# A change to a kernel

A Trainium2 kernel in raw Bass. Each change is traced through the code before it is run; then its result is given, and at the end why.

## The inputs

From the reference program:

~~~python
D_MODEL = 1024
BATCH = 1
SEQ = 512
DEPTH = 1
LRU_WIDTH = D_MODEL * 5 // 4
LRU_HEADS = 10
LRU_HEAD_DIM = LRU_WIDTH // LRU_HEADS
LRU_C = 8.0
LRU_CONV = 4
POOL_WIDTH = D_MODEL
POOL_WINDOWS = (2, 4, 8, 16)
POOL_GROUPS = len(POOL_WINDOWS)
POOL_GROUP_DIM = POOL_WIDTH // POOL_GROUPS
N_BRANCHES = 2
IN_WIDTH = LRU_WIDTH + POOL_WIDTH + N_BRANCHES * D_MODEL
D_FF = D_MODEL * 11 // 4
FFN_CONV = 3
RMS_EPS = 1e-6
SSM_WIDTH = 512
SSM_GROUP = 16
SSM_GROUPS = SSM_WIDTH // SSM_GROUP
SSM_STATE = 64
ATT_HEADS = 8
ATT_HEAD_DIM = 64
ATT_WIDTH = ATT_HEADS * ATT_HEAD_DIM
KV_LATENT = 128
IDX_HEADS = 4
IDX_HEAD_DIM = 64
TOPK_MAX = 256
Q_BLOCK = 128
FFN_HIDDEN = ((-(-8 * D_MODEL // 3) + 255) // 256) * 256
IN_SIZES = (SSM_WIDTH, ATT_WIDTH, KV_LATENT, IDX_HEADS * IDX_HEAD_DIM, IDX_HEAD_DIM, IDX_HEADS, D_MODEL, D_MODEL)
D_IN = sum(IN_SIZES)
EPS = 1e-6
_drawn_inputs = setup_inputs
def setup_inputs(seed=0):
    out = dict(first_inputs(seed))
    for name, value in second_inputs(seed + 1).items():
        if name != "x":
            out[name + "_2"] = value
    return out
def setup_inputs(seed=0):
    import zlib
    import numpy as np
    out = dict(_drawn_inputs(seed))
    spreads = {}
    factors = {'b_gate': 8.0,
     'ba_f': 8.0,
     'bx_f': 8.0,
     'ba_b': 8.0,
     'bx_b': 8.0,
     'b_pool': 8.0,
     'conv_f_b': 7.528,
     'b_mod_2': 5.779,
     'norm1_g_2': 8.0,
     'ssm_a_re_2': 64.0,
     'ssm_a_im_2': 64.0,
     'ssm_log_dt_2': 64.0,
     'ssm_b_re_2': 64.0,
     'ssm_b_im_2': 64.0,
     'ssm_c_re_2': 64.0,
     'ssm_c_im_2': 64.0,
     'b_ssm_glu_2': 46.898,
     'kv_norm_g_2': 8.0,
     'idx_k_norm_g_2': 8.0,
     'norm2_g_2': 3.892}
    for name, (base, spread) in spreads.items():
        noise = np.random.default_rng([zlib.crc32(name.encode()), seed]).standard_normal(out[name].shape)
        drawn = base * np.exp(spread * noise) if base else spread * noise
        out[name] = jnp.asarray(drawn.astype(out[name].dtype))
    for name, factor in factors.items():
        out[name] = (out[name] * factor).astype(out[name].dtype)
    return out
~~~

## The kernel

This version passes the check below. Parts that the changes do not touch are left out, as marked.

~~~python
from contextlib import ExitStack
import numpy as np
import concourse.bass as bass
from concourse import mybir
F32 = mybir.dt.float32
F32R = mybir.dt.float32r
ALU = mybir.AluOpType
ACT = mybir.ActivationFunctionType
S = 512
UB = 8
NRAW = 3
NHL = 3
LOOK = 2
NBLK = 1976
NUNIT = NBLK // UB
EPS = 1e-6
NEG = -3.0e38
BIG = 1.0e30
NBANK = 8
VECS = [
    ("g_mix", 8), ("b_gate", 16), ("conv_a_w", 40), ("conv_a_b", 10),
    ("ba_f", 10), ("bx_f", 10), ("ba_b", 10), ("bx_b", 10), ("lam_f", 10), ("lam_b", 10),
    ("b_pool", 8), ("pool_scale", 8), ("g_ffn", 8), ("conv_f_w", 132), ("conv_f_b", 44),
    ("g_final", 8), ("c_2", 8), ("b_mod_2", 48), ("norm1_g_2", 8), ("ssm_a_re_2", 16),
    ("ssm_a_im_2", 16), ("ssm_log_dt_2", 16), ("ssm_d_2", 4), ("b_ssm_glu_2", 16),
    ("kv_norm_g_2", 1), ("idx_k_norm_g_2", 1), ("norm2_g_2", 8), ("final_g_2", 8),
]
VOFF = {}
NV = 0
# ... lines 30 to 32 left out
SMALL = [("t0", 20), ("t1", 20), ("t2", 20), ("t3", 20), ("half8", 20), ("neg8", 20), ("mag", 16),
# ... lines 34 to 37 left out
SOFF = {}
# ... lines 39 to 43 left out
MIX = []
# ... lines 45 to 62 left out
FIRST_IN = [("w_in", 0), ("w_in", 10), ("w_in", 1), ("w_in", 11)]
FIRST_UP = [("w_up", 0), ("w_up", 22), ("w_up", 1), ("w_up", 23)]
FIRST_IN_2 = [("w_in_2", 0), ("w_in_2", 1), ("w_in_2", 2), ("w_in_2", 3)]
FIRST_FFN_2 = [("w_ffn_gate_2", 0), ("w_ffn_up_2", 0), ("w_ffn_gate_2", 1), ("w_ffn_up_2", 1)]
UP_STEPS = (0, 0, 1, 1, 0, 1) + (0, 1, 1, 0, 1) * 3 + (0,)
MOD_FROM = 3
ORDER = (
# ... lines 70 to 73 left out
ROOTS = [1, 2, 3, "ki", "ck", 5, 6]
class Book:
    def __init__(self):
        self.events, self.gone, self.home, self.before, self.real = {}, {}, {}, {}, False
    def note(self, name, event):
        if self.real:
            assert self.events[name] == event, name
        else:
            assert name not in self.events, name
            self.events[name] = event
    def free(self, name, event):
        if not self.real:
            self.gone.setdefault(name, []).append(event)
    def at(self, *name):
        return self.events[name] if self.real else self.events.get(name, (None, 0))
    def freed(self, *name):
        most = {}
        for b in self.before[name]:
            for sem, n in self.gone[b] if self.real else self.gone.get(b, ()):
                if n > most.get(id(sem), (sem, 0))[1]:
                    most[id(sem)] = (sem, n)
        return list(most.values())
class Sig:
    def __init__(self, book, sem, by=1):
        self.book, self.sem, self.by, self.n = book, sem, by, 0
    def tick(self, name=None, *freed):
        self.n += self.by
        if name:
            self.book.note(name, (self.sem, self.n))
        self.release(*freed)
        return self.sem, self.by
    def note(self, *name):
        self.book.note(name, (self.sem, self.n))
    def release(self, *freed):
        for f in freed:
            self.book.free(f, (self.sem, self.n))
    def now(self):
        return self.sem, self.n
class Eng:
    def __init__(self, eng):
        self.eng, self.seen = eng, {}
    def wait_ge(self, *events):
        for sem, value in events:
            if value > self.seen.get(id(sem), 0):
                self.seen[id(sem)] = value
                self.eng.wait_ge(sem, value)
class Counting:
    def done(self, *args, **kw):
        return self
    then_inc = wait_ge = matmul = transpose = activation = preload_act_table = dma_start = done
    tensor_tensor = tensor_scalar = scalar_tensor_tensor = tensor_tensor_scan = tensor_copy = done
    reciprocal = memset = max = match_replace = tensor_tensor_reduce = done
class Units:
    def __init__(self):
        self.blocks, self.next = 0, 0
    def due(self, n):
        out = []
        for b in range(self.blocks, self.blocks + n):
            if b % UB == 0:
                out += range(self.next, min(b // UB + LOOK + 1, NUNIT))
                self.next = max(self.next, min(b // UB + LOOK + 1, NUNIT))
        self.blocks += n
        return out
    def ahead(self):
        u = -(-self.blocks // UB)
        last = min(u + NHL, self.blocks // UB + NHL, NUNIT)
        out = list(range(self.next, last))
        self.next = max(self.next, last)
        return out
class Kit:
    def __init__(self, nc, top, x_d, w_d, mod_d, vec_d, cst_d, inv_d, ssm_d, uk_d, spill_d, tab_d,
                 out_d):
        self.nc = nc
        self.x_d, self.w_d, self.mod_d, self.vec_d, self.cst_d, self.inv_d = (
            x_d, w_d, mod_d, vec_d, cst_d, inv_d)
        self.ssm_d, self.uk_d, self.spill_d, self.tab_d, self.out_d = (
            ssm_d, uk_d, spill_d, tab_d, out_d)
        self.plan = []
        self.book = book = Book()
        self.at, self.freed = book.at, book.freed
        def sig(name, by=1):
            s = Sig(book, top.enter_context(nc.semaphore(name)), by)
            self.sigs.append(s)
            return s
        self.sigs = []
        self.pe_done, self.act_done = sig("pe_done"), sig("act_done")
        self.dve_done, self.pool_done = sig("dve_done"), sig("pool_done")
        self.w_hi, self.w_lo = sig("w_hi"), sig("w_lo")
        self.raw_in = [sig(f"raw_in{i}", 16) for i in range(NRAW)]
        self.mod_in = [sig(f"mod_in{i}", 16) for i in range(2)]
        self.x_in = [sig(f"x_in{i}", 16) for i in range(8)]
        self.vec_in, self.ident_in, self.tri_in, self.inv_in = (
            sig(n, 16) for n in ("vec_in", "ident_in", "tri_in", "inv_in"))
        self.ssm_in, self.uk_in, self.ki_in = (sig(n, 16) for n in ("ssm_in", "uk_in", "ki_in"))
        self.tab_out = sig("tab_out", 16)
        self.tab_in = [sig(f"tab_in{i}", 16) for i in range(3)]
        self.gate_io = [sig(f"gate_io{i}", 16) for i in range(16)]
        self.y_out = [sig(f"y_out{i}", 16) for i in range(2)]
        def sb(name, shape, dt=F32):
            return top.enter_context(nc.sbuf_tensor(name, shape, dt))
        self.banks = [top.enter_context(nc.psum_tensor(f"ps{i}", [128, S], F32))[:, :]
                      for i in range(NBANK)]
        self.raw = sb("raw", [128, NRAW, UB * 128])
        self.whi = sb("whi", [128, NHL, UB * 128], F32R)
        self.wlo = sb("wlo", [128, NHL, UB * 128], F32R)
        self.vec = sb("vec", [128, NV])
        self.cst = sb("cst", [128, 3, 128])
        self.sml = sb("sml", [128, 900])
        self.ident, self.ones, self.tri = (self.cst[:, i, :] for i in range(3))
        self.base = (nc.sbuf_base + 31) // 32 * 32
        self.slots = (nc.sbuf_usable_end - self.base) // (4 * S)
        self.made = {}
        self.bank = {}
    def vc(self, name, j=0, n=1):
        return self.vec[:, VOFF[name] + j:VOFF[name] + j + n]
    def sm(self, name, j=0, n=1):
        return self.sml[:, SOFF[name] + j:SOFF[name] + j + n]
    def place(self, i, n):
        if (i, n) not in self.made:
            self.made[i, n] = [self.nc.alloc_sbuf_tensor_at(
                f"pl_{k}{i}_{n}", [128, n * S], t, offset=self.base + 4 * S * i)[:, :]
                for k, t in (("f", F32), ("r", F32R))]
        return self.made[i, n]
    def sb(self, *name):
        return self.place(*self.book.home[name])[0]
    def sr(self, *name):
        return self.place(*self.book.home[name])[1]
    def ps(self, *name):
        return self.banks[self.bank[name]]
def layout(k):
    home, before = k.book.home, k.book.before
    free = [(i, None) for i in range(k.slots)]
    def put(name, i, n, old):
        assert name not in home, name
        home[name] = (i, n)
        before[name] = [o for o in dict.fromkeys(old) if o is not None]
    def take(*name):
        i, old = free.pop(0)
        put(name, i, 1, [old])
    def run(names, n):
        have = dict(free)
        i = next(i for i in sorted(have) if all(i + j in have for j in range(n)))
        free[:] = [f for f in free if not i <= f[0] < i + n]
        if len(names) == 1:
            put(names[0], i, n, [have[i + j] for j in range(n)])
        else:
            for j, name in enumerate(names):
                put(name, i + j, 1, [have[i + j]])
    def give(*name):
        i, n = home[name]
        free.extend((i + j, name) for j in range(n))
    def pair(*name):
        take(*name, "hi")
        take(*name, "lo")
    def give_pair(*name):
        give(*name, "hi")
        give(*name, "lo")
    def squares(n, m, keep=0):
        take("sq", n, m)
        if m != keep:
            give("sq", n, m)
    def rows(n):
        give("sq", n, 0)
        take("diag", n)
        give("diag", n)
    def normed(n, pairs):
        run([(pairs, m, h) for m in range(8) for h in ("hi", "lo")], 16)
        for m in range(8):
            take("nf", n, m)
            give("nf", n, m)
# ... lines 244 to 303 left out
    def constants():
        for _ in range(8):
            yield
        run([("trig",)], 2)
        take("tq", 0)
        take("tq", 1)
        yield
        run([("tabw",)], 2)
        for _ in range(16):
            yield
        for n in (("tabw",), ("tq", 0), ("tq", 1), ("trig",)):
            give(*n)
    consts = constants()
    for _ in range(8):
        next(consts)
    def glu_1(j):
        give("up", 22 + j)
        pair("act1", j)
        give("up", j)
    for j in range(22):
        take("up", j)
        if j:
            glu_1(j - 1)
        take("up", 22 + j)
        for _ in range(UP_STEPS[j]):
            next(consts, None)
    glu_1(21)
    for m in range(8):
        give_pair("h2", m)
    run([("ssm",)], 6)
    run([("uk",)], 2)
    for m in range(8):
        squares("g", m)
        squares(3, m)
# ... lines 338 to 359 left out
        def outputs(s):
            give("q1", s)
            give("q3", s)
            if s % 4 == 3:
                pair("ys", s // 4)
                give("xs", s // 4)
# ... lines 366 to 428 left out
        def scores(hh):
            for t in (3, 2, 1, 0):
                take("fs", hh, t)
                if t in (2, 0):
                    yield
# ... lines 434 to 452 left out
    def gates():
        for g in range(16):
            for _ in range(3):
                yield
            take("gate", g)
            give("gate", g)
            yield
    def glu():
        for m in range(8):
            take("sg", m)
            take("side", m)
            for _ in range(3):
                yield
            give("sg", m)
            yield
# ... lines 468 to 500 left out
def tensor_engine(k, T):
    at, sb, sr, done = k.at, k.sb, k.sr, k.pe_done
    matmul, transpose = T.eng.matmul, T.eng.transpose
    free = [(i, None) for i in range(NBANK - 1)]
    ready = set()
    k.plan.clear()
    def take(*tile):
        i, old = free.pop(0)
        k.bank[tile] = i
        k.book.before[tile] = [old] if old else []
        T.wait_ge(*k.freed(*tile))
        return k.banks[i]
    def give(*tile):
        free.append((k.bank[tile], tile))
    def block(tile, kk, pair, out, start, stop):
        u, j = divmod(len(k.plan), UB)
        k.plan.append((tile[0], kk, tile[1]))
        c = slice(128 * j, 128 * j + 128)
        wh, wl = k.whi[:, u % NHL, c], k.wlo[:, u % NHL, c]
        if j == 0:
            T.wait_ge(at("w_lo", u))
        T.wait_ge(at(pair, kk, "hi"))
        matmul(out, wh, sr(pair, kk, "hi"), start=start, stop=False)
        matmul(out, wl, sr(pair, kk, "hi"), start=False, stop=False)
        T.wait_ge(at(pair, kk, "lo"))
        mm = matmul(out, wh, sr(pair, kk, "lo"), start=False, stop=stop)
        if stop or j == UB - 1:
            mm.then_inc(*done.tick(tile if stop else None))
        if j == UB - 1:
            done.note("unit", u)
    def tile(w, m, ks, pair):
        if (w, m) in ready:
            return
        out = take(w, m)
        for kk in ks:
            block((w, m), kk, pair, out, kk == ks[0], kk == ks[-1])
        give(w, m)
    def first(tiles, pair):
        outs = []
        for kk in range(8):
            for n, t in enumerate(tiles):
                if kk == 0:
                    outs.append(take(*t))
                block(t, kk, pair, outs[n], kk == 0, kk == 7)
        for t in tiles:
            give(*t)
            ready.add(t)
    def squares_sum(norms, rows=128):
        b = take("sums", norms[0])
        for n in norms:
            T.wait_ge(at("sq_sum", n))
        T.wait_ge(at("ones"))
        for i, n in enumerate(norms):
            for t in range(4):
                c = 4 * i + t
                mm = matmul(b[:, c:c + 1], sb("sq", n, 0)[0:rows, 128 * t:128 * t + 128],
                            k.ones[0:rows, 0:1], start=True, stop=True)
        mm.then_inc(*done.tick(("sums", norms[0]), *[("sq", n, 0) for n in norms]))
        give("sums", norms[0])
    def to_rows(n):
        b = take("rows", n)
        T.wait_ge(at("diag", n))
        matmul(b, k.ones, sb("diag", n), start=True, stop=True).then_inc(
            *done.tick(("rows", n), ("diag", n)))
        give("rows", n)
# ... lines 566 to 598 left out
    def mod_sum(j):
        T.wait_ge(at("mod_acc", 8 * j + 7))
        for q in range(8):
            mm = matmul(k.banks[7][:, 8 * j + q:8 * j + q + 1],
                        sb("macc")[:, 128 * q:128 * q + 128], k.ones[:, 0:1],
                        start=True, stop=True)
        mm.then_inc(*done.tick(("mod_sum", j)))
    k.bank["mod_sum",] = 7
    steps = 0
    def mod_step():
        nonlocal steps
        if steps and steps % 8 == 0:
            mod_sum(steps // 8 - 1)
        steps += 1
# ... lines 613 to 623 left out
    def turn_b(c):
        b = take("s5_turn", c)
        T.wait_ge(at("s5_b"))
        for j in range(4):
            mm = transpose(b[:, 128 * j:128 * j + 128],
                           k.ssm[:, c, 4 * j:4 * j + 4, :].rearrange("p s n -> p (s n)"), k.ident)
        mm.then_inc(*done.tick(("s5_turn", c)))
        give("s5_turn", c)
# ... lines 632 to 731 left out
        def latent(hh):
            rows = slice(64 * (hh % 2), 64 * (hh % 2) + 64)
            b = take("ql_ps", hh)
            T.wait_ge(at("qt", hh // 2), at("uk"))
            matmul(b, k.uk[rows, 0, 128 * (hh // 2):128 * (hh // 2) + 128],
                   sb("qt", hh // 2)[rows], start=True, stop=True).then_inc(
                *done.tick(("ql_ps", hh), *([("qt", hh // 2)] if hh % 2 else [])))
            give("ql_ps", hh)
        def scores(hh):
            for t in (3, 2, 1, 0):
                b = take("sc", hh, t)
                T.wait_ge(at("ql", hh), at("ck"))
                matmul(b[:, 0:128 * (t + 1)], sb("ql", hh)[:, 128 * t:128 * t + 128],
                       sb("ck")[:, 0:128 * (t + 1)], start=True, stop=True).then_inc(
                    *done.tick(("sc", hh, t), *([("ql", hh)] if t == 0 else [])))
                if t in (2, 0):
                    give("sc", hh, t + 1)
                    give("sc", hh, t)
                    yield
# ... lines 751 to 786 left out
    def gates():
        for g in range(16):
            b = take("w_in_2", 12 + g)
            for i in range(8):
                block(("w_in_2", 12 + g), i, "u", b, i == 0, i == 7)
                if i in (1, 3, 5):
                    yield
            give("w_in_2", 12 + g)
            yield
    def glu():
        for m in range(8):
            bs = [take("w_ssm_glu_2", 8 + m), take("w_ssm_glu_2", m)]
            for b, o in zip(bs, (8 + m, m)):
                for i in range(4):
                    block(("w_ssm_glu_2", o), i, "ys", b, i == 0, i == 3)
                    if i == 1:
                        yield
                give("w_ssm_glu_2", o)
                yield
# ... lines 806 to 816 left out
    squares_sum([5])
    to_rows(5)
    first(FIRST_FFN_2, "h5")
    for j in range(22):
        tile("w_ffn_gate_2", j, range(8), "h5")
        tile("w_ffn_up_2", j, range(8), "h5")
    done.release(*[("h5", i, h) for i in range(8) for h in ("hi", "lo")])
    for m in range(8):
        tile("w_ffn_down_2", m, range(22), "act2")
    squares_sum([6])
    to_rows(6)
    assert len(k.plan) == NBLK
def scalar_engine(k, A):
    at, sb, sr, ps, freed, vc, sm, done = k.at, k.sb, k.sr, k.ps, k.freed, k.vc, k.sm, k.act_done
    act = A.eng.activation
    units = Units()
    def halves(due):
        for u in due:
            A.wait_ge(at("raw", u))
            if u >= NHL:
                A.wait_ge(at("unit", u - NHL))
            act(k.whi[:, u % NHL, :], k.raw[:, u % NRAW, :], ACT.Copy).then_inc(
                *k.w_hi.tick(("w_hi", u)))
    def weights(n):
        halves(units.due(n))
    def square(n, m, src, made, scale=1.0, last=False):
        if last:
            A.eng.preload_act_table(ACT.Sqrt)
        A.wait_ge(at(*made), *freed("sq", n, m))
        act(sb("sq", n, m), src, ACT.Square, scale=scale).then_inc(*done.tick(("sq", n, m)))
    def root(n, width):
        A.wait_ge(at("sums", n))
        act(sm("r", 4 * ROOTS.index(n), 4), ps("sums", n)[:, 0:4], ACT.Sqrt, bias=EPS,
            scale=1.0 / width).then_inc(*done.tick(("root", n), ("sums", n)))
    def rounded(pair, m, src, made):
        A.wait_ge(at(*made), *freed(pair, m, "hi"))
        act(sr(pair, m, "hi"), src, ACT.Copy).then_inc(*done.tick((pair, m, "hi")))
    def normed(n, pair, shift=None):
        halves(units.ahead())
        for m in range(8):
            A.wait_ge(at("nf", n, m), *freed(pair, m, "hi"))
            if shift:
                act(sr(pair, m, "hi"), sb("nf", n, m), ACT.Identity, bias=shift(m)).then_inc(
                    *done.tick((pair, m, "hi")))
            else:
                act(sr(pair, m, "hi"), sb("nf", n, m), ACT.Copy).then_inc(
                    *done.tick((pair, m, "hi")))
        weights(32)
    for m in range(4):
        A.eng.dma_start(sb("x0", m), k.x_d[m]).then_inc(*k.x_in[m].tick(("x0", m)))
    for m in range(8):
        square(1, m, sb("x0", m), ("x0", m), last=m == 7)
    A.wait_ge(at("vec"), at("ident"), at("tri"))
    root(1, 1024)
# ... lines 871 to 874 left out
    def gate_a(m):
        weights(8)
        A.wait_ge(at("w_in", 18 + m), *freed("ga", m))
        act(sb("ga", m), ps("w_in", 18 + m), ACT.Sigmoid, bias=vc("b_gate", m)).then_inc(
            *done.tick(("ga", m), ("w_in", 18 + m)))
    for kind, i in MIX:
        if kind == "ga":
            gate_a(i)
        elif kind == "pool":
# ... lines 884 to 886 left out
            A.wait_ge(at("w_in", 10 + i), at("pl_zero", i))
            act(sb("pl", i)[:, w // 2:w // 2 + S], ps("w_in", 10 + i), ACT.Copy).then_inc(
                *done.tick(("pl_in", i), ("w_in", 10 + i)))
        elif kind == "lru_in":
# ... lines 891 to 893 left out
            act(sb("xa", i), ps("w_in", i), ACT.Identity, bias=vc("conv_a_b", i),
                scale=vc("conv_a_w", 20 + i)).then_inc(*done.tick(("xa_tap", i)))
        elif kind == "lru":
            weights(4)
# ... lines 898 to 902 left out
            for d in range(2):
                A.wait_ge(at("rr", d, i), at("lam"), *freed("th", d, i))
                act(sb("th", d, i), sb("rr", d, i), ACT.Tanh,
                    scale=sm("half8", 10 * d + i)).then_inc(*done.tick(("th", d, i)))
            for d in range(2):
                A.wait_ge(at("th", d, i))
                act(sb("rr", d, i), sb("rr", d, i), ACT.Exp,
                    scale=sm("neg8", 10 * d + i)).then_inc(*done.tick(("decay", d, i)))
            for d in range(2):
                A.wait_ge(at("th", d, i))
# ... lines 913 to 922 left out
    def constants():
        act(sm("dt", 0, 16), vc("ssm_log_dt_2", 0, 16), ACT.Exp).then_inc(*done.tick(("s5_dt",)))
        yield
        yield
        A.wait_ge(at("s5_decay"))
        act(sm("mag", 0, 16), sm("ang", 0, 16), ACT.Exp).then_inc(*done.tick(("s5_mag",)))
        yield
        yield
        A.wait_ge(at("s5_angles"))
        act(sm("ps", 0, 16), sm("rr", 0, 16), ACT.Sin).then_inc(*done.tick(("s5_sin",)))
        act(sm("pc", 0, 16), sm("kk", 0, 16), ACT.Sin).then_inc(*done.tick(("s5_cos",)))
        yield
# ... lines 935 to 945 left out
    act(sm("cond", 0, 8), vc("c_2", 0, 8), ACT.Silu).then_inc(*done.tick(("cond",)))
    def up(j):
        if j not in (0, 1, 22, 23):
            weights(8)
        A.wait_ge(at("w_up", j), *freed("up", j))
        act(sb("up", j), ps("w_up", j), ACT.Identity, bias=vc("conv_f_b", j),
            scale=vc("conv_f_w", 44 + j)).then_inc(*done.tick(("up_tap", j)))
    def gelu(j):
        A.wait_ge(at("up", j))
        act(sb("up", j), sb("up", j), ACT.Gelu_apprx_tanh).then_inc(*done.tick(("gelu", j)))
    for j in range(22):
        up(j)
# ... lines 958 to 961 left out
    for m in range(8):
# ... lines 963 to 965 left out
        if m == 5:
            for c in range(2):
                A.wait_ge(at("s5_turn", c), *freed("ssm"))
                act(k.bt[:, c].rearrange("p j n -> p (j n)"), ps("s5_turn", c),
                    ACT.Copy).then_inc(*done.tick(("s5_bt", c), ("s5_turn", c)))
    root(3, 1024)
    A.wait_ge(at("mean2"))
    act(sm("r2", 0, 4), sm("r2", 0, 4), ACT.Sqrt, bias=EPS, scale=1.0 / 1024).then_inc(
        *done.tick(("root2",)))
    normed(3, "u", lambda m: sm("mod", m))
    for j in range(4):
        A.wait_ge(at("w_in_2", j), *freed("xs", j))
        act(sb("xs", j), ps("w_in_2", j), ACT.Copy).then_inc(
            *done.tick(("xs", j), ("w_in_2", j)))
    def s5():
        def outputs(s):
            if s % 4 == 3:
                j = s // 4
                A.wait_ge(at("s5_skip", j))
                act(sb("xs", j), sb("xs", j), ACT.Gelu_apprx_tanh).then_inc(
                    *done.tick(("s5_gelu", j)))
                rounded("ys", j, sb("xs", j), ("s5_gelu", j))
# ... lines 988 to 995 left out
        yield
    def proj(tile, w, scale=1.0, made=None):
        weights(8)
        A.wait_ge(at("w_in_2", w), *freed(*tile))
        act(sb(*tile), ps("w_in_2", w), ACT.Copy, scale=scale).then_inc(
            *done.tick(made or tile, ("w_in_2", w)))
    def dsa():
# ... lines 1003 to 1010 left out
        act(sm("wi", 0, 16).rearrange("p (t n) -> p t n", t=4),
            ps("kw_turn").rearrange("p (t n) -> p t n", t=4)[:, :, 64:68], ACT.Copy,
            scale=0.5).then_inc(*done.tick(("wi",), ("kw_turn",)))
        yield
        root("ki", 64)
# ... lines 1016 to 1019 left out
        for t in (3, 2, 1):
# ... lines 1021 to 1026 left out
            for rnd in (2, 5, 8, 11, 14):
# ... lines 1028 to 1035 left out
                elif t == 3 and rnd == 8:
                    A.wait_ge(at("ck_turn"), *freed("nat"))
                    act(sb("nat"), ps("ck_turn"), ACT.Copy).then_inc(
                        *done.tick(("nat",), ("ck_turn",)))
                yield
# ... lines 1041 to 1043 left out
        def latent(hh):
            A.wait_ge(at("ql_ps", hh), *freed("ql", hh))
            act(sb("ql", hh), ps("ql_ps", hh), ACT.Copy).then_inc(
                *done.tick(("ql", hh), ("ql_ps", hh)))
        def scores(hh):
            for t in (3, 2, 1, 0):
                kmax = 128 * (t + 1)
                A.wait_ge(at("p_max", hh, t))
                act(sb("fs", hh, t)[:, 0:kmax], sb("fs", hh, t)[:, 0:kmax], ACT.Exp,
                    bias=sm("nm", 4 * (hh % 2) + t),
                    accum_out=sm("rsm", 4 * (hh % 2) + t)).then_inc(*done.tick(("p_exp", hh, t)))
                if t in (2, 0):
                    yield
# ... lines 1057 to 1059 left out
        for hh in range(8):
# ... lines 1061 to 1064 left out
            for t in (3, 2, 1, 0):
# ... lines 1066 to 1069 left out
                act(k.pt[:, 0:t + 1, 128 * t:128 * t + 128],
                    ps("p_turn", hh, t)[:, 0:kmax].rearrange("p (k n) -> p k n", n=128),
                    ACT.Copy).then_inc(*done.tick(("pt", hh, t), ("p_turn", hh, t)))
            yield
            A.wait_ge(at("o_ps", hh), *freed("o", hh))
            act(sb("o", hh), ps("o_ps", hh), ACT.Copy).then_inc(
                *done.tick(("o", hh), ("o_ps", hh)))
            yield
            if hh % 2:
                rounded("att", hh // 2, ps("att_ps", hh // 2), ("att_ps", hh // 2))
    def gates():
        for g in range(16):
# ... lines 1082 to 1088 left out
            A.wait_ge(at("gate", g))
            A.eng.dma_start(k.spill_d[g], sb("gate", g)).then_inc(
                *k.gate_io[g].tick(("gate_out", g), ("gate", g)))
            yield
# ... lines 1093 to 1133 left out
def vector_engine(k, V):
    at, sb, sr, ps, freed, vc, sm, done = k.at, k.sb, k.sr, k.ps, k.freed, k.vc, k.sm, k.dve_done
    tt, ts, stt = V.eng.tensor_tensor, V.eng.tensor_scalar, V.eng.scalar_tensor_tensor
    scan, copy, memset = V.eng.tensor_tensor_scan, V.eng.tensor_copy, V.eng.memset
    reciprocal = V.eng.reciprocal
    def add_square(n, m, last=7):
        if m:
            V.wait_ge(at("sq", n, m), at("sq", n, 0), done.now())
            tt(sb("sq", n, 0), sb("sq", n, 0), sb("sq", n, m), ALU.add).then_inc(
                *done.tick(("sq_sum", n) if m == last else None, ("sq", n, m)))
    def diagonal(n, cols, made):
        V.wait_ge(at(*made), *freed("diag", n))
        tt(sb("diag", n).rearrange("p (t n) -> p t n", t=4),
           k.ident.unsqueeze(1).broadcast_to([128, 4, 128]),
           cols.unsqueeze(2).broadcast_to([128, 4, 128]), ALU.mult).then_inc(
            *done.tick(("diag", n)))
    def inverse(n):
        r = sm("r", 4 * ROOTS.index(n), 4)
        V.wait_ge(at("root", n))
        reciprocal(r, r).then_inc(*done.tick(("inv_rms", n)))
    def rest(pair, m, src, *freed_by):
        V.wait_ge(at(pair, m, "hi"), *freed(pair, m, "lo"))
        tt(sr(pair, m, "lo"), src, sr(pair, m, "hi").bitcast(F32), ALU.subtract).then_inc(
            *done.tick((pair, m, "lo"), *freed_by))
    def halves(pair, m, src, *freed_by):
        V.wait_ge(done.now(), *freed(pair, m, "hi"))
        copy(sr(pair, m, "hi"), src).then_inc(*done.tick((pair, m, "hi")))
        rest(pair, m, src, *freed_by)
    def normed(n, pair, xname, made, gain, shift=None):
        for m in range(8):
            V.wait_ge(at("rows", n), at(*made, m), *freed("nf", n, m))
            stt(sb("nf", n, m), sb(xname, m), gain(m), ps("rows", n), ALU.mult,
                ALU.mult).then_inc(*done.tick(("nf", n, m), *([("rows", n)] if m == 7 else [])))
            if shift:
                V.wait_ge(at(pair, m, "hi"), *freed(pair, m, "lo"))
                stt(sr(pair, m, "lo"), sb("nf", n, m), shift(m), sr(pair, m, "hi").bitcast(F32),
                    ALU.add, ALU.subtract).then_inc(*done.tick((pair, m, "lo"), ("nf", n, m)))
            else:
                rest(pair, m, sb("nf", n, m), ("nf", n, m))
# ... lines 1173 to 1209 left out
    def lru_in(i):
        xa, u = sb("xa", i), ps("w_in", i)
        V.wait_ge(at("xa_tap", i))
        for q, o, s in ((0, slice(2, S), slice(0, S - 2)), (1, slice(1, S), slice(0, S - 1)),
                        (3, slice(0, S - 1), slice(1, S))):
            if q:
                V.wait_ge(done.now())
            stt(xa[:, o], u[:, s], vc("conv_a_w", 10 * q + i), xa[:, o], ALU.mult,
                ALU.add).then_inc(*done.tick(("xa", i) if q == 3 else None,
                                             *([("w_in", i)] if q == 3 else [])))
        halves("xp", i, xa)
# ... lines 1221 to 1241 left out
    def pool(t):
# ... lines 1243 to 1257 left out
        V.wait_ge(done.now())
        tt(prev[:, 0:S], prev[:, 0:S], f0[:, w // 2:w // 2 + S], ALU.subtract).then_inc(
            *done.tick())
        halves("pooled", t, prev[:, 0:S], ("pl", t), ("inv",))
    def pool_mix(t):
        V.wait_ge(at("w_pool", t), *freed("mix", t))
        ts(sb("mix", t), ps("w_pool", t), vc("b_pool", t), vc("pool_scale", t), ALU.add,
           ALU.mult).then_inc(*done.tick(None, ("w_pool", t)))
        halves("yb", t, sb("mix", t), ("mix", t))
    def branch_b(m):
        V.wait_ge(at("tb_gate", m), at("p_b", m))
        tt(sb("tb", m), ps("p_b", m), sb("tb", m), ALU.mult).then_inc(
            *done.tick(("tb", m), ("p_b", m)))
# ... lines 1271 to 1281 left out
    def bc(ap, n):
        return ap.unsqueeze(2).broadcast_to([128, 16, n])
    def constants():
# ... lines 1285 to 1309 left out
        V.wait_ge(done.now())
        ts(rr, rr, 3.1415925, -3.1415925, ALU.min, ALU.max).then_inc(*done.tick())
        V.wait_ge(done.now())
        ts(kk, rr, -1.0, None, ALU.mult).then_inc(*done.tick())
        V.wait_ge(done.now())
        tt(kk, kk, rr, ALU.min).then_inc(*done.tick())
        V.wait_ge(done.now())
        ts(kk, kk, float(np.pi / 2), None, ALU.add).then_inc(*done.tick(("s5_angles",)))
# ... lines 1318 to 1341 left out
        for l in range(8):
# ... lines 1343 to 1345 left out
            V.wait_ge(done.now())
            tt(pc[l + 1], ta, tb, ALU.subtract).then_inc(*done.tick())
            stt(pn[l + 1], pc[l], 2.0, pn[l], ALU.mult, ALU.mult).then_inc(*done.tick())
            if l == 3:
# ... lines 1350 to 1359 left out
        for l in range(5):
# ... lines 1361 to 1365 left out
            V.wait_ge(done.now())
            tt(ctab[:, :, hi], ctab[:, :, hi], tv[:, :, 0:n], ALU.subtract).then_inc(*done.tick())
            tt(stab[:, :, hi], stab[:, :, lo], bc(pc[l], n), ALU.mult).then_inc(*done.tick())
            tt(t2v[:, :, 0:n], ctab[:, :, lo], bc(pn[l], n), ALU.mult).then_inc(*done.tick())
# ... lines 1370 to 1373 left out
        for s in range(16):
# ... lines 1375 to 1377 left out
            for l in range(5, 9):
# ... lines 1379 to 1384 left out
                V.wait_ge(done.now())
                stt(tc[:, hi], tc[:, lo], pcl, q1[:, lo], ALU.mult, ALU.subtract).then_inc(
                    *done.tick())
                stt(tn[:, hi], tn[:, lo], pcl, q2[:, lo], ALU.mult, ALU.add).then_inc(
# ... lines 1389 to 1423 left out
    inverse(2)
    diagonal(2, sm("r", 4, 4), ("inv_rms", 2))
    normed(2, "h2", "x", ("x", 2), lambda m: vc("g_ffn", m))
    def up(j):
        f, b = sb("up", j), ps("w_up", j)
        V.wait_ge(at("up_tap", j))
        stt(f[:, 1:S], b[:, 0:S - 1], vc("conv_f_w", j), f[:, 1:S], ALU.mult, ALU.add).then_inc(
            *done.tick())
        V.wait_ge(done.now())
        stt(f[:, 0:S - 1], b[:, 1:S], vc("conv_f_w", 88 + j), f[:, 0:S - 1], ALU.mult,
            ALU.add).then_inc(*done.tick(("up", j), ("w_up", j)))
    def glu_1(j):
        g = sb("up", j)
        V.wait_ge(at("gelu", j), at("up", 22 + j))
        tt(g, g, sb("up", 22 + j), ALU.mult).then_inc(*done.tick(None, ("up", 22 + j)))
        halves("act1", j, g, ("up", j))
    for j in range(22):
        up(j)
        if j:
            glu_1(j - 1)
        if j >= MOD_FROM:
            mod_step()
        up(22 + j)
        if j >= MOD_FROM:
            mod_step()
        for _ in range(UP_STEPS[j]):
            next(consts, None)
    glu_1(21)
    def s5_matrices():
        tv = sb("sq5", 0).rearrange("p (s n) -> p s n", s=16)
        t2v = sb("sq5", 1).rearrange("p (s n) -> p s n", s=16)
# ... lines 1455 to 1461 left out
        V.wait_ge(done.now())
        tt(bre, bre, t2v, ALU.subtract).then_inc(*done.tick())
        tt(bim, bim, tv, ALU.add).then_inc(*done.tick())
        ts(k.ssm[:, 3], k.ssm[:, 3], -1.0, None, ALU.mult).then_inc(
# ... lines 1466 to 1511 left out
        def outputs(s):
            if s % 4 == 3:
                j = s // 4
                V.wait_ge(at("s5_y", j), at("xs", j))
                stt(sb("xs", j), sb("xs", j), vc("ssm_d_2", j), ps("s5_y", j), ALU.mult,
                    ALU.add).then_inc(*done.tick(("s5_skip", j), ("s5_y", j)))
# ... lines 1518 to 1551 left out
    def dsa():
# ... lines 1553 to 1567 left out
        for t in (3, 2, 1):
# ... lines 1569 to 1584 left out
            for rnd in range(16):
                V.wait_ge(done.now())
                V.eng.max(m8, cur).then_inc(*done.tick())
                if rnd < 15:
                    V.wait_ge(done.now())
                    V.eng.match_replace(wk, m8, cur, -3.4e38).then_inc(*done.tick())
                    cur = wk
                if rnd in (2, 5, 8, 11, 14):
# ... lines 1593 to 1611 left out
            V.wait_ge(equal)
            scan(wk, e1, e1, 0.0, ALU.add, ALU.max).then_inc(*done.tick())
            V.wait_ge(done.now(), missing)
            stt(e1, wk, need, e1, ALU.is_le, ALU.mult).then_inc(*done.tick())
# ... lines 1616 to 1656 left out
    def glu():
        for m in range(8):
            yield
            yield
            yield
            V.wait_ge(at("glu_gate", m), at("w_ssm_glu_2", m))
            stt(sb("side", m), ps("w_ssm_glu_2", m), vc("b_ssm_glu_2", m), sb("side", m), ALU.add,
                ALU.mult).then_inc(*done.tick(("glu_out", m), ("w_ssm_glu_2", m)))
            yield
# ... lines 1666 to 1677 left out
    def gated_add(col, m, w, old, new, n):
        V.wait_ge(at(w, m), at("x", old, m))
        stt(sb("x", m), ps(w, m), sm("mod", col + m), sb("x", m), ALU.mult, ALU.add).then_inc(
            *done.tick(("x", new, m), (w, m)))
        add_square(n, m)
# ... lines 1683 to 1689 left out
        V.wait_ge(at("silu", j), at("w_ffn_up_2", j))
        tt(sb("f2", j), ps("w_ffn_up_2", j), sb("f2", j), ALU.mult).then_inc(
            *done.tick(("f2", j), ("w_ffn_up_2", j)))
        rest("act2", j, sb("f2", j), ("f2", j))
    for m in range(8):
        gated_add(40, m, "w_ffn_down_2", 5, 6, 6)
    inverse(6)
    diagonal(6, sm("r", 4 * ROOTS.index(6), 4), ("inv_rms", 6))
    for m in range(8):
        V.wait_ge(at("rows", 6), at("x", 6, m))
        stt(sb("x", m), sb("x", m), vc("final_g_2", m), ps("rows", 6), ALU.mult,
            ALU.mult).then_inc(*done.tick(("x", 7, m)))
def gpsimd_engine(k, P):
    at, sb, sr, freed, done = k.at, k.sb, k.sr, k.freed, k.pool_done
    tt = P.eng.tensor_tensor
    units = Units()
    def halves(due):
        for u in due:
            h = k.whi[:, u % NHL, :].bitcast(F32)
            P.wait_ge(at("w_hi", u))
            tt(k.wlo[:, u % NHL, :], k.raw[:, u % NRAW, :], h, ALU.subtract).then_inc(
                *k.w_lo.tick(("w_lo", u)))
    def weights(n):
        halves(units.due(n))
    def normed():
        halves(units.ahead())
        weights(32)
    P.eng.dma_start(k.vec[:, :], k.vec_d).then_inc(*k.vec_in.tick(("vec",)))
    P.eng.dma_start(k.ident, k.cst_d[0]).then_inc(*k.ident_in.tick(("ident",)))
    P.eng.dma_start(k.tri, k.cst_d[1]).then_inc(*k.tri_in.tick(("tri",)))
    normed()
    for kind, i in MIX:
        if kind == "bb":
            weights(16)
        elif kind == "ga" or (kind in ("pool", "lru_in") and i > 1):
            weights(8)
        elif kind == "lru":
# ... lines 1727 to 1734 left out
    def s5():
        def outputs(s):
            if s % 4 == 3:
                j = s // 4
                P.wait_ge(at("ys", j, "hi"), *freed("ys", j, "lo"))
                tt(sr("ys", j, "lo"), sb("xs", j), sr("ys", j, "hi").bitcast(F32),
                   ALU.subtract).then_inc(*done.tick(("ys", j, "lo"), ("xs", j)))
        for s in range(16):
            q1, q2, q3, q4 = (sb(f"q{i}", s) for i in (1, 2, 3, 4))
# ... lines 1744 to 1746 left out
            P.wait_ge(at("turn_im", s))
            tt(q3, q3, q4, ALU.subtract).then_inc(*done.tick(("turned_im", s)))
            yield
            P.wait_ge(at("back_re", s))
            tt(q1, q1, q2, ALU.subtract).then_inc(*done.tick(("z_re", s), ("q2", s)))
            P.wait_ge(at("back_im", s))
            tt(q3, q3, q4, ALU.add).then_inc(*done.tick(("z_im", s), ("q4", s)))
# ... lines 1754 to 1778 left out
    def gates():
        while True:
            weights(2)
            yield
    def glu():
        for m in range(8):
            for _ in range(3):
                weights(2)
                yield
            weights(2)
            P.wait_ge(at("glu_out", m), at("sg", m))
            tt(sb("side", m), sb("side", m), sb("sg", m), ALU.mult).then_inc(
                *done.tick(("side", m), ("sg", m)))
            yield
    steps = {"d": dsa(), "s": s5(), "g": gates(), "u": glu()}
    left = 64
    for c in ORDER:
        if c == "g":
            left -= 1
        if c != "g" or left >= 0:
            next(steps[c], None)
    weights(32 + 64)
    normed()
    weights(42 * 8 - 16 + 8 * 22)
def sync_engine(k, Q):
    at, sb, freed = k.at, k.sb, k.freed
    dma = Q.eng.dma_start
    units = Units()
    def load(u):
        if u < NUNIT:
            if u >= NRAW:
                Q.wait_ge(at("w_lo", u - NRAW))
            dma(k.raw[:, u % NRAW, :], k.w_d[u]).then_inc(*k.raw_in[u % NRAW].tick(("raw", u)))
    def weights(n):
        for u in units.due(n):
            load(u + NRAW)
    def normed():
        for u in units.ahead():
            load(u + NRAW)
        weights(32)
    for m in range(4, 8):
        dma(sb("x0", m), k.x_d[m]).then_inc(*k.x_in[m].tick(("x0", m)))
    for u in range(NRAW):
        load(u)
    dma(k.inv, k.inv_d).then_inc(*k.inv_in.tick(("inv",)))
    normed()
    for kind, i in MIX:
        if kind == "bb":
            weights(16)
        elif kind == "ga" or (kind in ("pool", "lru_in") and i > 1):
            weights(8)
        elif kind == "lru":
            weights(4)
        elif kind == "pmix":
            weights(2)
    for m in range(8):
# ... lines 1835 to 1837 left out
        Q.wait_ge(*freed("x", m))
        dma(sb("x", m), k.x_d[m]).then_inc(*k.x_in[m].tick(("x", 1, m)))
    weights(64)
    loads, steps = 0, 0
    def load_mod():
        nonlocal loads
        if loads < 48 and loads <= max(steps, 1):
            u = loads
            Q.wait_ge(*([at("mod_acc", u - 2)] if u > 1 else freed("mring")))
            dma(sb("mring")[:, 1024 * (u % 2):1024 * (u % 2) + 1024], k.mod_d[u]).then_inc(
                *k.mod_in[u % 2].tick(("mod", u)))
            loads += 1
    def constants():
        for _ in range(9):
            yield
        for s in range(16):
            yield
            Q.wait_ge(at("tab_made", s))
            dma(k.tab_d[s], sb("tabw")).then_inc(
                *k.tab_out.tick(("tab_out", s), *([("tabw",)] if s == 15 else [])))
    consts = constants()
# ... lines 1859 to 1872 left out
    Q.wait_ge(*freed("ssm"))
    dma(k.ssm, k.ssm_d).then_inc(*k.ssm_in.tick(("ssm",)))
    Q.wait_ge(*freed("uk"))
    dma(k.uk, k.uk_d).then_inc(*k.uk_in.tick(("uk",)))
    for m in range(8):
        load_mod()
# ... lines 1879 to 1887 left out
    def load_table(s):
        if s < 16:
            Q.wait_ge(*([at("back_im", s - 3)] if s > 2 else freed("tbuf")), at("tab_out", s))
            dma(sb("tbuf")[:, 2 * S * (s % 3):2 * S * (s % 3 + 1)], k.tab_d[s]).then_inc(
                *k.tab_in[s % 3].tick(("tab", s)))
    def s5():
        load_table(0)
        load_table(1)
        for s in range(16):
            load_table(s + 2)
            yield
            yield
            yield
            if s:
                yield
        yield
    def dsa():
# ... lines 1905 to 1911 left out
        Q.wait_ge(at("ki"), at("wi"), at("kw_turn"))
        dma(sb("kw")[64:128], sb("kw")[0:64]).then_inc(*k.ki_in.tick(("ki_2",)))
        yield
        yield
# ... lines 1916 to 1928 left out
    def gates():
        while True:
            weights(2)
            yield
    def load_gate(g):
        Q.wait_ge(at("gate_out", g), *freed("sg", g))
        dma(sb("sg", g), k.spill_d[g]).then_inc(*k.gate_io[g].tick(("sg", g)))
    def glu():
        for m in range(8):
            load_gate(m)
            for _ in range(4):
                weights(2)
                yield
# ... lines 1942 to 1957 left out
    for m in (0, 2, 4, 6):
        Q.wait_ge(at("x", 7, m))
        dma(k.out_d[m], sb("x", m)).then_inc(*k.y_out[0].tick(("y", m)))
    for g in range(16):
        Q.wait_ge(at("sg", g))
    Q.wait_ge(at("y", 6), at("y", 7))
def build(nc, *tensors):
    with ExitStack() as top:
# ... lines 1966 to 1972 left out
        for real in (False, True):
            k.book.real = real
            for s in k.sigs:
                s.n = 0
            def eng(e):
                return Eng(e if real else Counting())
            tensor_engine(k, eng(nc.tensor))
# ... lines 1980 to 2008 left out
    def put(name, a):
        a = np.asarray(a).reshape(-1, 128).T
        vec[:, VOFF[name]:VOFF[name] + a.shape[1]] = a
# ... lines 2012 to 2026 left out
        lo = np.clip(t - wd // 2, 0, S - 1)
        hi = np.clip(t + wd // 2 - 1, 0, S - 1)
# ... lines 2029 to 2044 left out
SHAPES = {"x": (8, 128, S), "w": (NUNIT, 128, UB * 128), "mod": (48, 128, 1024),
          "vec": (128, NV), "cst": (2, 128, 128), "inv": (128, 4, S), "ssm": (128, 4, 16, 32),
          "uk": (128, 2, 512)}
def program(nc):
    aps = [nc.dram_tensor(f"in_{n}", s, F32, kind="ExternalInput").ap() for n, s in SHAPES.items()]
    out = nc.dram_tensor("out_t", (8, 128, S), F32, kind="ExternalOutput").ap()
    spill = nc.dram_tensor("spill", (16, 128, S), F32, kind="Internal").ap()
    tab = nc.dram_tensor("tab", (16, 128, 2 * S), F32, kind="Internal").ap()
    return build(nc, *aps, spill, tab, out)
def kernel(**inputs):
    from concourse import bacc
    from concourse.bass_utils import run_bass_kernel_spmd
    nc = bacc.Bacc("TRN2", target_bir_lowering=False, num_devices=1)
    plan = program(nc)
    arrays = {f"in_{k}": v for k, v in lay_out(inputs, plan).items()}
    r = run_bass_kernel_spmd(nc, [arrays], core_ids=[0])
    y = r.results[0]["out_t"]
    return np.ascontiguousarray(np.asarray(y).reshape(1024, S).T)[None]
~~~

## The check

Each version is built for the chip and then run in the instruction-level simulator with its race detector on. The run must end, and the outputs must be finite and agree with the reference within bounds. A version can fail by a data race, a semaphore race, a deadlock, NaN or inf, wrong values, a read of memory that it has not written, or a refusal by the build. The simulator fills memory that was never written with NaN and refuses most reads of bytes that still belong to an earlier tile.

## Change 1, to the kernel above

~~~diff
--- before.py
+++ after.py
@@ -9,8 +9,8 @@
 S = 512
 UB = 8
 NRAW = 3
-NHL = 3
-LOOK = 2
+NHI = 3
+NLO = 4
 NBLK = 1976
 NUNIT = NBLK // UB
 EPS = 1e-6
@@ -124,19 +124,17 @@
     tensor_tensor = tensor_scalar = scalar_tensor_tensor = tensor_tensor_scan = tensor_copy = done
     reciprocal = memset = max = match_replace = tensor_tensor_reduce = done
 class Units:
-    def __init__(self):
-        self.blocks, self.next = 0, 0
+    def __init__(self, depth):
+        self.blocks, self.next, self.depth = 0, 0, depth
     def due(self, n):
         out = []
         for b in range(self.blocks, self.blocks + n):
             if b % UB == 0:
-                out += range(self.next, min(b // UB + LOOK + 1, NUNIT))
-                self.next = max(self.next, min(b // UB + LOOK + 1, NUNIT))
+                out += self.ahead(b)
         self.blocks += n
         return out
-    def ahead(self):
-        u = -(-self.blocks // UB)
-        last = min(u + NHL, self.blocks // UB + NHL, NUNIT)
+    def ahead(self, b=None):
+        last = min((self.blocks if b is None else b) // UB + self.depth, NUNIT)
         out = list(range(self.next, last))
         self.next = max(self.next, last)
         return out
@@ -158,7 +156,8 @@
         self.sigs = []
         self.pe_done, self.act_done = sig("pe_done"), sig("act_done")
         self.dve_done, self.pool_done = sig("dve_done"), sig("pool_done")
-        self.w_hi, self.w_lo = sig("w_hi"), sig("w_lo")
+        self.w_hi, self.w_neg = sig("w_hi"), sig("w_neg")
+        self.w_lo = [sig(f"w_lo{i}", 16) for i in range(NLO)]
         self.raw_in = [sig(f"raw_in{i}", 16) for i in range(NRAW)]
         self.mod_in = [sig(f"mod_in{i}", 16) for i in range(2)]
         self.x_in = [sig(f"x_in{i}", 16) for i in range(8)]
@@ -174,8 +173,8 @@
         self.banks = [top.enter_context(nc.psum_tensor(f"ps{i}", [128, S], F32))[:, :]
                       for i in range(NBANK)]
         self.raw = sb("raw", [128, NRAW, UB * 128])
-        self.whi = sb("whi", [128, NHL, UB * 128], F32R)
-        self.wlo = sb("wlo", [128, NHL, UB * 128], F32R)
+        self.whi = sb("whi", [128, NHI, UB * 128], F32R)
+        self.wlo = sb("wlo", [128, NLO, UB * 128], F32R)
         self.vec = sb("vec", [128, NV])
         self.cst = sb("cst", [128, 3, 128])
         self.sml = sb("sml", [128, 900])
@@ -318,8 +317,9 @@
         next(consts)
     def glu_1(j):
         give("up", 22 + j)
-        pair("act1", j)
-        give("up", j)
+        take("act1", j, "hi")
+        home["act1", j, "lo"] = home["up", j]
+        before["act1", j, "lo"] = []
     for j in range(22):
         take("up", j)
         if j:
@@ -516,9 +516,9 @@
         u, j = divmod(len(k.plan), UB)
         k.plan.append((tile[0], kk, tile[1]))
         c = slice(128 * j, 128 * j + 128)
-        wh, wl = k.whi[:, u % NHL, c], k.wlo[:, u % NHL, c]
+        wh, wl = k.whi[:, u % NHI, c], k.wlo[:, u % NLO, c]
         if j == 0:
-            T.wait_ge(at("w_lo", u))
+            T.wait_ge(at("w_hi", u), at("w_lo", u))
         T.wait_ge(at(pair, kk, "hi"))
         matmul(out, wh, sr(pair, kk, "hi"), start=start, stop=False)
         matmul(out, wl, sr(pair, kk, "hi"), start=False, stop=False)
@@ -829,16 +829,22 @@
 def scalar_engine(k, A):
     at, sb, sr, ps, freed, vc, sm, done = k.at, k.sb, k.sr, k.ps, k.freed, k.vc, k.sm, k.act_done
     act = A.eng.activation
-    units = Units()
-    def halves(due):
+    his, los = Units(NHI), Units(NLO)
+    def rounded_weights(due, neg):
         for u in due:
             A.wait_ge(at("raw", u))
-            if u >= NHL:
-                A.wait_ge(at("unit", u - NHL))
-            act(k.whi[:, u % NHL, :], k.raw[:, u % NRAW, :], ACT.Copy).then_inc(
+            if u >= NHI:
+                A.wait_ge(at("unit", u - NHI))
+            act(k.whi[:, u % NHI, :], k.raw[:, u % NRAW, :], ACT.Copy).then_inc(
                 *k.w_hi.tick(("w_hi", u)))
+        for u in neg:
+            A.wait_ge(at("raw", u))
+            if u >= NLO:
+                A.wait_ge(at("unit", u - NLO))
+            act(k.wlo[:, u % NLO, :], k.raw[:, u % NRAW, :], ACT.Copy, scale=-1.0).then_inc(
+                *k.w_neg.tick(("w_neg", u)))
     def weights(n):
-        halves(units.due(n))
+        rounded_weights(his.due(n), los.due(n))
     def square(n, m, src, made, scale=1.0, last=False):
         if last:
             A.eng.preload_act_table(ACT.Sqrt)
@@ -852,7 +858,7 @@
         A.wait_ge(at(*made), *freed(pair, m, "hi"))
         act(sr(pair, m, "hi"), src, ACT.Copy).then_inc(*done.tick((pair, m, "hi")))
     def normed(n, pair, shift=None):
-        halves(units.ahead())
+        rounded_weights(his.ahead(), los.ahead())
         for m in range(8):
             A.wait_ge(at("nf", n, m), *freed(pair, m, "hi"))
             if shift:
@@ -1436,7 +1442,7 @@
         g = sb("up", j)
         V.wait_ge(at("gelu", j), at("up", 22 + j))
         tt(g, g, sb("up", 22 + j), ALU.mult).then_inc(*done.tick(None, ("up", 22 + j)))
-        halves("act1", j, g, ("up", j))
+        halves("act1", j, g)
     for j in range(22):
         up(j)
         if j:
@@ -1702,13 +1708,12 @@
 def gpsimd_engine(k, P):
     at, sb, sr, freed, done = k.at, k.sb, k.sr, k.freed, k.pool_done
     tt = P.eng.tensor_tensor
-    units = Units()
+    units = Units(NLO)
     def halves(due):
         for u in due:
-            h = k.whi[:, u % NHL, :].bitcast(F32)
-            P.wait_ge(at("w_hi", u))
-            tt(k.wlo[:, u % NHL, :], k.raw[:, u % NRAW, :], h, ALU.subtract).then_inc(
-                *k.w_lo.tick(("w_lo", u)))
+            P.wait_ge(at("w_neg", u))
+            P.eng.dma_start(k.wlo[:, u % NLO, :].bitcast(F32), k.raw[:, u % NRAW, :],
+                            accum_op=ALU.add).then_inc(*k.w_lo[u % NLO].tick(("w_lo", u)))
     def weights(n):
         halves(units.due(n))
     def normed():
@@ -1803,11 +1808,11 @@
 def sync_engine(k, Q):
     at, sb, freed = k.at, k.sb, k.freed
     dma = Q.eng.dma_start
-    units = Units()
+    units = Units(NLO)
     def load(u):
         if u < NUNIT:
             if u >= NRAW:
-                Q.wait_ge(at("w_lo", u - NRAW))
+                Q.wait_ge(at("w_lo", u - NRAW), at("w_hi", u - NRAW))
             dma(k.raw[:, u % NRAW, :], k.w_d[u]).then_inc(*k.raw_in[u % NRAW].tick(("raw", u)))
     def weights(n):
         for u in units.due(n):
~~~

### Trace

1. The hunks in order.
- Constants: NHL and LOOK go; NHI = 3 and NLO = 4 come.
- `Units` takes a depth; `due` calls `ahead(b)`, whose limit is `b // UB + depth`.
- Semaphores: `w_lo` becomes four semaphores stepping by 16; `w_neg` is new.
- `wlo` has four slots of 4096 bytes instead of three.
- Layout `glu_1`: only `act1 hi` is taken; `act1 lo` shares the home of `up j`.
- PE `block`: indices u % 3 and u % 4, with waits on `w_hi` and `w_lo`.
- ACT: `rounded_weights` writes `whi`, then minus the rounded weight into `wlo`.
- DVE `glu_1`: no release of `up j`.
- GpSimd: an accumulating DMA raw -> wlo replaces the subtract.
- Sync: depth 4, and a raw reload waits on `w_lo` and `w_hi` of u-3.

2. Arithmetic of the low half. ACT writes `ACT.Copy, scale=-1.0` into an F32R slot, so the slot holds -round(w), and `whi` holds round(w). The DMA adds raw, giving w - round(w), the value of the old subtract. Rounding is symmetric in sign if it is to nearest or by truncation of magnitude, so the two halves still sum to w. The value is no longer rounded to F32R on write. It is a small correction term, so any rounding inside the multiply costs little. The numbers hold.

3. Legality of the DMA. It accumulates and comes from the GpSimd queue; the Trainium skill (DMA: Bandwidth & Descriptors) allows accumulation only on SWDGE. Both sides are float32 through `.bitcast(F32)`, so there is no cast. Each destination element, [128, 1024], is named once. Does the builder demand that a F32R matmul operand be written as F32R? The Trainium skill does not say, so this stays a residual risk of a refusal.

4. Who else touches the wlo slot during the read-modify-write? The same skill page warns that nothing holds the bytes in between. Before it, ACT's write is closed by `P.wait_ge(at("w_neg", u))`. After it, PE waits `at("w_lo", u)` at j == 0. The next ACT write to slot u % 4 is for u+4 and waits `at("unit", u)`, whose PE work waited on `w_lo` u. Slot 0 trips: u = 0, 4, 8. Last unit 246 uses slot 2 and waited on unit 242. Ordered.

5. Semaphore counts. `w_lo[0]`: u = 0 gives 16, u = 4 gives 32. Could two be in flight on one semaphore? DMA 4 needs `w_neg` 4, hence unit 0, hence value 16 reached. No. `raw_in[u % 3]`: load 3 waits `w_lo` 0, which follows ACT's wait on raw 0, so no mixing there either.

6. Raw slot reuse. The readers of raw u are ACT high, ACT negative and the DMA. Load u+3 waits `w_lo` u (after `w_neg` u) and `w_hi` u. All three readers are covered. `whi` slot u % 3: the writer waits unit u-3; GpSimd no longer reads `whi`. Covered.

7. Start-up, by hand. ACT `his.ahead()` = 0,1,2; `los.ahead()` = 0,1,2,3. Negative 3 waits raw 3, which waits `w_lo` 0 and `w_hi` 0; both come from earlier work. Sync `ahead` = 0..3 issues loads 3,4,5,6; load 6 waits `w_hi` 3. ACT `weights(32)`: high 3,4,5, then negative 4,5,6. High 3 waits unit 0, high 5 waits raw 5 (from `w_lo` 2) and unit 2. Negative 6 waits raw 6, which needs `w_lo` 3 and `w_hi` 3, both earlier. PE unit 3 has its halves. It moves.

8. Does the high list placed before the negative list lock for a larger n? At aligned unit B, highs through B+1 and negatives through B+2 are done. A call of N units asks for highs through B+1+N; high u needs raw u, thus negative u-3, so u may reach B+5 and N may be 4. ACT's printed calls are 32, 8 and 4 blocks, at most N = 4. A call above 32 blocks would lock; `weights(32 + 64)` is GpSimd's, where each u is served in turn. ACT's calls for the last phases are left out, as is the tail of its code.

9. Sync now waits one unit further: at block b it issues load b//8+6, waiting `w_hi` b//8+3, which ACT emits only at block b+8. Does anything before block b+8 need a later Sync DMA? Around w_out, block 464 would wait `w_hi` 61, which needs unit 58 and no x load if ACT calls weights ahead of its squares. In `glu`, `load_gate(m)` precedes the weights of its own m, so m+1's load may be late harmlessly. `load_table(s + 2)` runs two tables ahead, which leaves slack. The copy for `ki_2` has only two yields before its likely use, and four "g" steps may pass before Sync is released. ORDER and parts of dsa are left out, so this remains open as a possible deadlock, not a shown one.

10. `ahead` against the old form: min(ceil + 3, floor + 3) is floor + 3, the same for the highs. For the negatives, floor + 3 needs unit floor - 1, already due. At the tail the cap NUNIT = 247 stops all of them, and `if u < NUNIT` stops loads.

11. In-place `act1 lo`. `rest` reads src g and `act1 hi` and writes g's own bytes, same pattern, elementwise; it waits `at(pair, m, "hi")`, so the copy has read g. Earlier readers of g (gelu, the multiply) are ordered by `at("gelu", j)` and `done.now()`. `before` is an empty list, so `freed` returns nothing and no key is missing. The slot passes on under the name `act1 lo`, and `up j` is no longer given, so it has one owner.

12. Space. wlo adds 4096 bytes, two slots. At `glu_1` the old layout held the pair plus `up j` for a moment; the new one holds one fewer. The total depends on left-out layout lines and cannot be formed.

13. Weighing. The printed orderings close everywhere. The riskiest new access is the accumulate into `wlo`, closed by `P.wait_ge(at("w_neg", u))` before and `at("w_lo", u)` after. The remaining doubts are, first, Sync's longer wait or a large unprinted ACT call (deadlock), then a refusal over the F32R operand. A pass is the forecast.

Verdict before the run: it passes the check (chance of passing: 60 in 100).

### Result

The version passed the check.

## Why change 1 passed

A near version read memory that it had not written, or went out of bounds:

~~~text
RuntimeError: Attempt to read data for sbuf tensor wlo_50 (id: 12) accessed memory that's potentially conflicting with
  - raw_49 (line 183, 
~~~

From that version to this one (the hunks that bear on the fault; 4 others are left out):

~~~diff
--- before.py
+++ after.py
@@ -173,15 +173,12 @@
         self.banks = [top.enter_context(nc.psum_tensor(f"ps{i}", [128, S], F32))[:, :]
                       for i in range(NBANK)]
-        self.whi = sb("whi", [128, NHL, UB * 128], F32R)
-        self.wneg = sb("wneg", [128, NNEG, UB * 128], F32R)
+        self.raw = sb("raw", [128, NRAW, UB * 128])
+        self.whi = sb("whi", [128, NHI, UB * 128], F32R)
+        self.wlo = sb("wlo", [128, NLO, UB * 128], F32R)
         self.vec = sb("vec", [128, NV])
         self.cst = sb("cst", [128, 3, 128])
         self.sml = sb("sml", [128, 900])
         self.ident, self.ones, self.tri = (self.cst[:, i, :] for i in range(3))
-        at = (nc.sbuf_base + 31) // 32 * 32
-        self.raw, self.wlo = (
-            nc.alloc_sbuf_tensor_at(n, [128, NRAW * UB * 128], t, offset=at)[:, :].rearrange(
-                "p (u n) -> p u n", u=NRAW) for n, t in (("raw", F32), ("wlo", F32R)))
-        self.base = at + 4 * NRAW * UB * 128
+        self.base = (nc.sbuf_base + 31) // 32 * 32
         self.slots = (nc.sbuf_usable_end - self.base) // (4 * S)
         self.made = {}
@@ -520,7 +517,7 @@
         k.plan.append((tile[0], kk, tile[1]))
         c = slice(128 * j, 128 * j + 128)
-        wh, wl = k.whi[:, u % NHL, c], k.wlo[:, u % NRAW, c]
+        wh, wl = k.whi[:, u % NHI, c], k.wlo[:, u % NLO, c]
         if j == 0:
-            T.wait_ge(at("w_lo", u))
+            T.wait_ge(at("w_hi", u), at("w_lo", u))
         T.wait_ge(at(pair, kk, "hi"))
         matmul(out, wh, sr(pair, kk, "hi"), start=start, stop=False)
@@ -833,18 +830,20 @@
     at, sb, sr, ps, freed, vc, sm, done = k.at, k.sb, k.sr, k.ps, k.freed, k.vc, k.sm, k.act_done
     act = A.eng.activation
-    units = Units(NHL)
-    def halves(due):
+    his, los = Units(NHI), Units(NLO)
+    def rounded_weights(due, neg):
         for u in due:
             A.wait_ge(at("raw", u))
-            if u >= NHL:
-                A.wait_ge(at("unit", u - NHL))
-            act(k.whi[:, u % NHL, :], k.raw[:, u % NRAW, :], ACT.Copy).then_inc(
+            if u >= NHI:
+                A.wait_ge(at("unit", u - NHI))
+            act(k.whi[:, u % NHI, :], k.raw[:, u % NRAW, :], ACT.Copy).then_inc(
                 *k.w_hi.tick(("w_hi", u)))
-            if u >= NNEG:
-                A.wait_ge(at("w_lo", u - NNEG))
-            act(k.wneg[:, u % NNEG, :], k.raw[:, u % NRAW, :], ACT.Copy, scale=-1.0).then_inc(
+        for u in neg:
+            A.wait_ge(at("raw", u))
+            if u >= NLO:
+                A.wait_ge(at("unit", u - NLO))
+            act(k.wlo[:, u % NLO, :], k.raw[:, u % NRAW, :], ACT.Copy, scale=-1.0).then_inc(
                 *k.w_neg.tick(("w_neg", u)))
     def weights(n):
-        halves(units.due(n))
+        rounded_weights(his.due(n), los.due(n))
     def square(n, m, src, made, scale=1.0, last=False):
         if last:
@@ -1710,10 +1709,10 @@
     at, sb, sr, freed, done = k.at, k.sb, k.sr, k.freed, k.pool_done
     tt = P.eng.tensor_tensor
-    units = Units(NHL)
+    units = Units(NLO)
     def halves(due):
         for u in due:
-            P.wait_ge(at("w_hi", u), at("w_neg", u))
-            P.eng.dma_start(k.raw[:, u % NRAW, :], k.wneg[:, u % NNEG, :].bitcast(F32),
-                            accum_op=ALU.add).then_inc(*k.w_lo[u % NRAW].tick(("w_lo", u)))
+            P.wait_ge(at("w_neg", u))
+            P.eng.dma_start(k.wlo[:, u % NLO, :].bitcast(F32), k.raw[:, u % NRAW, :],
+                            accum_op=ALU.add).then_inc(*k.w_lo[u % NLO].tick(("w_lo", u)))
     def weights(n):
         halves(units.due(n))
@@ -1810,15 +1809,16 @@
     at, sb, freed = k.at, k.sb, k.freed
     dma = Q.eng.dma_start
-    units = Units(NRAW, NRAW)
+    units = Units(NLO)
     def load(u):
-        if u >= NRAW:
-            Q.wait_ge(at("unit", u - NRAW))
-        dma(k.raw[:, u % NRAW, :], k.w_d[u]).then_inc(*k.raw_in[u % NRAW].tick(("raw", u)))
+        if u < NUNIT:
+            if u >= NRAW:
+                Q.wait_ge(at("w_lo", u - NRAW), at("w_hi", u - NRAW))
+            dma(k.raw[:, u % NRAW, :], k.w_d[u]).then_inc(*k.raw_in[u % NRAW].tick(("raw", u)))
     def weights(n):
         for u in units.due(n):
-            load(u)
+            load(u + NRAW)
     def normed():
         for u in units.ahead():
-            load(u)
+            load(u + NRAW)
         weights(32)
     for m in range(4, 8):
~~~

The easiest place to break is the low half, whose bytes two agents write before the PE reads them. ACT writes `k.wlo[:, u % NLO, :]` with `scale=-1.0`, the DMA adds raw into `k.wlo[:, u % NLO, :].bitcast(F32)`, and the PE reads `k.wlo[:, u % NLO, c]`: one tensor throughout. The order is held by `P.wait_ge(at("w_neg", u))`, `T.wait_ge(at("w_hi", u), at("w_lo", u))`, and `at("unit", u - NLO)` before the slot is rewritten. Raw keeps its own memory, and its reload waits for both `w_lo` and `w_hi` of u-3.

The near version put `raw` and `wlo` at one address with `alloc_sbuf_tensor_at`, accumulated into `k.raw[...]` and let the PE read `k.wlo[...]`. Its message names `wlo_50` as read and `raw_49` as conflicting, so the pair is certain; the exact instruction is cut off, likely the matmul on `wl`. The rule is the message's and the check's: bytes last written under one tensor may, in most reads, not be read under another. That is the simulator's bookkeeping; the chip was not run.

The same rule bears on `act1 lo`, placed in the home of `up j`. `rest` writes it through `sr(pair, m, "lo")` and `block` reads it through `sr(pair, kk, "lo")`, so the name last written is the name read.

The trace in hindsight. The forecast was right. Step 4 decided it: its waits before and after the accumulate are the real ones. Neither it nor step 11 asked under which tensor name the bytes are written and read, which is what failed the near version.

Step 8 is false in "A call above 32 blocks would lock": the limit is a fifth unit start. 33 blocks begun one block past a boundary have only 4, and after `los.ahead()` at a boundary a fifth start fits too.

Steps 8 and 9 rested on left-out ACT calls, ORDER and dsa; block 464 in step 9 comes from no printed line. The result settles the open doubts about deadlock, space, the build's acceptance of the F32R slot filled through `.bitcast(F32)`, and, within the check's bounds, the values.

To carry over. When a buffer becomes the target of an accumulating DMA, check the wait before it and the wait before the next reader, and check that the reader uses the same tensor name as the last writer rather than an alias at the same address.
